# A change to a kernel

A Trainium2 kernel in raw Bass for eight cores. Each change is traced through the code before it is run; then its result is given, and at the end why.

## The inputs

From the reference program:

~~~python
D_MODEL = 1024
BATCH = 4
SEQ = 4096
DEPTH = 1
DEC_BATCH = 16
DEC_SEQ = 16
PAST_LEN = 4096
CHUNK = 64
D_MIX = D_MODEL
D_POOL = D_MIX // 2
D_CONV = D_MIX - D_POOL
POOL_WINDOWS = (2, 4, 8, 16)
N_POOL_GROUPS = len(POOL_WINDOWS)
POOL_GROUP = D_POOL // N_POOL_GROUPS
POOL_HIST = max(POOL_WINDOWS) - 1
CONV_WIDTH = 31
CONV_HIST = CONV_WIDTH - 1
D_IN = 2 * D_POOL + 3 * D_CONV
RMS_EPS = 1e-6
LN_EPS = 1e-5
kernel_name = "hymba_pool_conformer_stream"
def setup_inputs(seed: int = 0) -> dict:
    key = jax.random.key(seed)
    ks = jax.random.split(key, 16)
    f32 = jnp.float32
    nrm = lambda k, s: jax.random.normal(k, s, f32)
    return {
        'x_prompt': nrm(ks[0], (BATCH, SEQ, D_MODEL)),
        'x_sample': nrm(ks[1], (DEC_BATCH, DEC_SEQ, D_MODEL)),
        'cache_pool': nrm(ks[2], (DEPTH, DEC_BATCH, POOL_HIST, D_POOL)),
        'cache_conv': 0.5 * nrm(ks[3], (DEPTH, DEC_BATCH, CONV_HIST, D_CONV)),
        'norm_g': 1.0 + 0.05 * nrm(ks[4], (DEPTH, D_MODEL)),
        'w_in': nrm(ks[5], (DEPTH, D_MODEL, D_IN)) * D_MODEL ** -0.5,
        'pool_mix': nrm(ks[6], (DEPTH, N_POOL_GROUPS, POOL_GROUP, POOL_GROUP)) * POOL_GROUP ** -0.5,
        'pool_scale': 1.0 + 0.1 * nrm(ks[7], (DEPTH, D_POOL)),
        'dw_w': nrm(ks[8], (DEPTH, CONV_WIDTH, D_CONV)) * CONV_WIDTH ** -0.5,
        'dw_b': 0.02 * nrm(ks[9], (DEPTH, D_CONV)),
        'ln_g': 1.0 + 0.05 * nrm(ks[10], (DEPTH, D_CONV)),
        'ln_b': 0.02 * nrm(ks[11], (DEPTH, D_CONV)),
        'pw_w': nrm(ks[12], (DEPTH, D_CONV, D_CONV)) * D_CONV ** -0.5,
        'pw_b': 0.02 * nrm(ks[13], (DEPTH, D_CONV)),
        'w_out': nrm(ks[14], (DEPTH, D_MIX, D_MODEL)) * D_MIX ** -0.5,
        'final_g': 1.0 + 0.05 * nrm(ks[15], (D_MODEL,)),
    }
~~~

## The kernel

This version passes the check below. Parts that the changes do not touch are left out, as marked.

~~~python
import functools
from contextlib import ExitStack
import numpy as np
import concourse.bass as bass
import concourse.mybir as mybir
from concourse.bass_utils import run_bass_kernel_spmd
F32 = mybir.dt.float32
BF16 = mybir.dt.bfloat16
ALU = mybir.AluOpType
AF = mybir.ActivationFunctionType
class Sched:
    def __init__(self, nc):
        self.nc = nc
        self.ops = []
        self.last_w = {}
        self.readers = {}
        self.last_dma = {}
        self.cur_batch = {}
        self.batch_last = {}
        self.over = []
    def op(self, eng, fn, reads=(), writes=(), dma=None, batch=None):
        idx = len(self.ops)
        deps = set()
        for k in reads:
            if k in self.last_w:
                deps.add(self.last_w[k])
        for k in writes:
            if k in self.last_w:
                deps.add(self.last_w[k])
            deps.update(self.readers.get(k, ()))
            if k not in self.last_w:
                for new, olds in self.over:
                    if k.startswith(new):
                        for old in olds:
                            if old in self.last_w:
                                deps.add(self.last_w[old])
                            deps.update(self.readers.get(old, ()))
        same_batch = (batch is not None and self.cur_batch.get(dma) == batch)
        if dma is not None and dma in self.last_dma and not same_batch:
            deps.add(self.last_dma[dma])
        deps.discard(idx)
        self.ops.append(dict(eng=eng, fn=fn, deps=deps, dma=dma, batch=batch))
        if batch is not None:
            self.cur_batch[dma] = batch
            self.batch_last[(dma, batch)] = idx
        if dma is not None:
            self.last_dma[dma] = idx
        for k in writes:
            self.last_w[k] = idx
            self.readers[k] = set()
        for k in reads:
            self.readers.setdefault(k, set()).add(idx)
        return idx
    def emit(self, stack):
# ... lines 55 to 67 left out
        for i, o in enumerate(ops):
            need = {}
            for d in o['deps']:
                if ops[d]['batch'] is not None:
                    if o['batch'] == ops[d]['batch'] and o['dma'] == ops[d]['dma']:
                        continue
                    d = self.batch_last[(ops[d]['dma'], ops[d]['batch'])]
                sd = ops[d]['stream']
                if sd == 'pe' and o['eng'] == 'pe' and o['dma'] is None:
                    continue
                if sd not in need or pos[d] > pos[need[sd]]:
# ... lines 79 to 98 left out
        for st in cnt:
            nm = ('d_' + st[1]) if isinstance(st, tuple) else ('e_' + st)
            sems[st] = stack.enter_context(nc.semaphore(nm))
        nwait = 0
        for i, o in enumerate(ops):
            e = engs[o['eng']]
            ws = list(o['waits'])
            attach = ws.pop() if (ws and o['fn'] is not None) else None
            for d in ws:
                e.wait_ge(sems[ops[d]['stream']], val[d])
# ... lines 109 to 120 left out
NPH = 16
NQ = 4
TAU = 128
VT = 130
UT = 129
WINS = (2, 4, 8, 16)
NTAP = 31
NG = 64
GCH = 8
NCHUNK = 8
EPS_RMS = 1e-6
EPS_LN = 1e-5
NPP = 153
NHG = 4
NXA = 8
def build_program():
    nc = bass.Bass("TRN2", target_bir_lowering=False)
    def din(name, shape):
        return nc.dram_tensor(name, list(shape), F32, kind="ExternalInput").ap()
    def dout(name, shape):
        return nc.dram_tensor(name, list(shape), F32, kind="ExternalOutput").ap()
# ... lines 142 to 151 left out
    rows_d = din("rows", (1, 512))
    wt_d = din("wtab", (128, NCHUNK, 384))
    pp_d = din("pp", (128, NPP))
    id_d = din("ident", (128, 128))
# ... lines 156 to 158 left out
    vd_d = nc.dram_tensor("vdram", [NQ, 512, 4 * VT], BF16, kind="Internal").ap()
    base = (nc.sbuf_base + 63) // 64 * 64
    top = nc.sbuf_usable_end
    with ExitStack() as st:
        def at(off, name, shape, dt):
            n = 1
            for s_ in shape[1:]:
                n *= s_
            n *= 2 if dt == BF16 else 4
            off = (off + 31) // 32 * 32
            assert base + off + n <= top, (name, base + off + n, top)
            return nc.alloc_sbuf_tensor_at(name, list(shape), dt, offset=base + off), off + n
# ... lines 171 to 178 left out
        z_vs = o
        VS, o = at(o, "VS", (128, NG, VT), BF16)
        STG = {}
        for i, m in enumerate((8, 9, 10, 11)):
            STG[m], z = at(16384 + 4096 * i, "STG%d" % m, (128, 1024), F32)
        for i, m in enumerate((0, 4, 1, 5)):
            STG[m], z = at(z_win + 24576 + 4096 * i, "STG%d" % m, (128, 1024), F32)
        for i, m in enumerate((2, 6, 3, 7)):
            STG[m], z = at(z_vs + 4096 * i, "STG%d" % m, (128, 1024), F32)
        MIXC = [None, None]
        MIXC[0], z = at(z_vs, "MIXC0", (128, 4, 512), BF16)
        MIXC[1], z = at(z, "MIXC1", (128, 4, 512), BF16)
        assert z <= o
        z_u = o
        U, o = at(o, "U", (128, 4, NPH, UT), F32)
        CO, z = at(z_u, "CO", (128, NPH, 512), F32)
        assert z <= o
        z_a = o
        XA = []
        for k in range(4):
            t, o = at(o, "XA%d" % k, (128, 1024), F32)
            XA.append(t)
        HG = []
        for k in range(NHG):
            t, o = at(o, "HG%d" % k, (128, 1024), BF16)
            HG.append(t)
        THH, o = at(o, "THH", (128, 4, 64), F32)
        SGPH, o = at(o, "SGPH", (128, 4, 32), F32)
        PRODS, o = at(o, "PRODS", (128, 2, 16, NTAP), F32)
        PSA, o = at(o, "PSA", (128, 2, 32), F32)
        ONE, o = at(o, "ONE", (1, 128), F32)
        PSB, o = at(o, "PSB", (128, 2, 32), F32)
        PL, z = at(z_a, "PL", (128, 4, NPH, TAU), BF16)
        z_p = z
        PA, z = at(z, "PA", (128, NPH, UT), F32)
        PB, z = at(z, "PB", (128, NPH, UT), F32)
        o = max(o, z)
        SGC = [None, None]
        SGC[0], z = at(z_p, "SGC0", (128, 4, 512), F32)
        SGC[1], z = at(z, "SGC1", (128, 4, 512), F32)
        assert z <= o
        z_v = o
        VST = [None, None]
        VST[0], o = at(o, "VST0", (128, 4, 4, VT), BF16)
        VST[1], o = at(o, "VST1", (128, 4, 4, VT), BF16)
        TH = [None, None]
        TH[0], o = at(o, "TH0", (128, 512), F32)
        TH[1], o = at(o, "TH1", (128, 512), F32)
        SGP = [None] * 4
        SGP[2], z = at(z_v, "SGP2", (128, 512), F32)
        SGP[3], z = at(z, "SGP3", (128, 512), F32)
        SGP[0], z = at(o - 4096, "SGP0", (128, 512), F32)
        SGP[1], z = at(z, "SGP1", (128, 512), F32)
        assert z <= o
        LNOT, z = at(z_v, "LNOT", (128, 4, 512), BF16)
        LNZH, z = at(z, "LNZH", (32, 512), F32)
        ST, z = at(z, "ST", (128, 540), F32)
        assert z <= o - 4096
        assert z <= o
        z_w = o
        WT = [None] * 4
        for k in range(3):
            WT[k], o = at(o, "WT%d" % k, (128, 24, 128), BF16)
        z = z_w
        for k in range(4, NXA):
            t, z = at(z, "XA%d" % k, (128, 1024), F32)
            XA.append(t)
        XR = [None] * 4
        z = z_w
        for k in range(4):
            XR[k], z = at(z, "XR%d" % k, (128, 1024), F32)
        assert z <= o
        GB, z = at(o, "GB", (128, 1024), F32)
        WT[3], o = at(o, "WT3", (128, 24, 128), BF16)
        WTAB = [None, None]
        WTAB[0], o = at(o, "WTAB0", (128, 24, 16), F32)
        WTAB[1], o = at(o, "WTAB1", (128, 24, 16), F32)
        FGB, z = at(z_win + 24576, "FGB", (128, 1024), F32)
        ID32, o = at(o, "ID32", (128, 128), F32)
        IDB, o = at(o, "IDB", (128, 128), BF16)
        PP, o = at(o, "PP", (128, NPP), F32)
        o = (o + 31) // 32 * 32
        NEGH, o = at(o, "NEGH", (128, 4), F32)
        STAT, o = at(o, "STAT", (128, 72), F32)
        BNS, o = at(o, "BNS", (128, 17, 6), F32)
        MV, o = at(o, "MV", (128, 17, 2), F32)
        RLN, o = at(o, "RLN", (128, 17), F32)
        NMR, o = at(o, "NMR", (128, 17), F32)
        o = (o + 31) // 32 * 32
        IOT, o = at(o, "IOT", (128, 16), F32)
        CNT, o = at(o, "CNT", (128, 16), F32)
        INV, o = at(o, "INV", (128, 4, 16), F32)
        T16, o = at(o, "T16", (128, 16), F32)
        V32T, o = at(o, "V32T", (128, 4, 32), F32)
        VH, o = at(o, "VH", (128, 4, 16, 2), BF16)
        XH, o = at(o, "XH", (64, 1024), F32)
        HTH, o = at(o, "HTH", (128, 8, 64), BF16)
        US, o = at(o, "US", (128, 4, 2, 32), F32)
        VS32, o = at(o, "VS32", (128, 4, 2, 48), F32)
        PLS, o = at(o, "PLS", (128, 4, 32), BF16)
        PMW, o = at(o, "PMW", (128, 4, 128), BF16)
        z = 2048
        SGCH, o = at(o, "SGCH", (128, 4, 32), F32)
        COS, o = at(o, "COS", (128, 4, 32), F32)
        MIXPH, o = at(o, "MIXPH", (128, 4, 32), BF16)
        MIXCH, z = at(z, "MIXCH", (128, 4, 32), BF16)
        LNOTH, z = at(z, "LNOTH", (128, 4, 32), BF16)
        o_end = o
        PSB_ = [st.enter_context(nc.psum_tensor("PS%d" % s, [128, 512], F32)) for s in range(8)]
        PSH = [p.bitcast(BF16)[:] for p in PSB_]
        S = Sched(nc)
        k_win = ['WIN%d' % m for m in range(12)]
        k_u = ['U%dq%d' % (c, q) for c in range(4) for q in range(4)] + ['U%dh' % c for c in range(4)]
        k_a = ['XA%d' % k for k in range(NXA)] + ['HG%d' % k for k in range(NHG)] + ['PSA', 'PSB', 'PRS', 'ONE'] + \
            ['THH%d' % c for c in range(4)] + ['SGPH%d' % c for c in range(4)]
        k_v = ['VST%dc%d' % (s, c) for s in range(2) for c in range(4)] + ['VST0h', 'VST1h', 'TH0', 'TH1']
        k_w = ['WT%d_%d' % (s, j) for s in range(4) for j in range(8)]
        k_v0 = ['VST0c%d' % c for c in range(4)] + ['VST0h']
        k_v1 = ['VST1c%d' % c for c in range(4)] + ['VST1h']
        k_h0 = ['HT%d' % p for p in range(4)]
        for p in range(8, 16):
            S.over.append(('HT%d' % p, ['STG%d' % m for m in (8, 9, 10, 11)]))
        for m in (12, 16):
            S.over.append(('WIN%d' % m, ['STG%d' % i for i in (0, 4, 1, 5)]))
        for q in range(4):
            S.over.append(('VS%d' % q, ['STG%d' % i for i in (2, 6, 3, 7)]))
        for new, olds in (
                ('WOUT', k_win), ('PWW', k_win), ('DWB', k_win),
                ('MIXC', ['VS%d' % q for q in range(4)]), ('CO', k_u),
                ('PL', k_a), ('PA', k_a), ('PB', k_a), ('SGC', ['PA', 'PB']),
                ('SGP0', ['TH0']), ('SGP1', ['TH1']), ('SGP2', k_v0), ('SGP3', k_v0),
                ('LNOT', k_v0 + ['SGP2', 'SGP3']), ('LNZH', k_v0 + k_v1), ('XR', k_w),
                ('WT0_', ['XA%d' % k for k in range(4, NXA)]), ('WT1_', ['XA%d' % k for k in range(4, NXA)]),
                ('WT2_', ['XA%d' % k for k in range(4, NXA)]), ('WT3_', ['GB']), ('STO', k_v1),
                ('FGB', ['WIN12']),
                ('JUNKB', k_h0),
                ('MIXCH', k_h0), ('THLNO', k_h0), ('T16', [])):
            S.over.append((new, olds))
        held = set()
        cnt = dict(ps=0, hg=0, th=0, sgp=0, lt=0)
        def psum():
            while cnt['ps'] % 8 in held:
                cnt['ps'] += 1
            i = cnt['ps'] % 8
            cnt['ps'] += 1
            return i, 'PS%d' % i
        def r3(ap, a):
            return ap.rearrange("p (a b) -> p a b", a=a)
        def load(dst, src, key, chan, eng='sp', extra=()):
            S.op(eng, lambda e: e.dma_start(out=dst, in_=src), writes=[key] + list(extra), dma=chan)
        def act(out, in_, func, reads, writes, **kw):
            S.op('act', lambda e: e.activation(out=out, in_=in_, func=func, **kw), reads=reads, writes=writes)
        def tt(out, a, b, op, reads, writes, eng='dve'):
            S.op(eng, lambda e: e.tensor_tensor(out=out, in0=a, in1=b, op=op), reads=reads, writes=writes)
        def ts(out, a, s1, op0, reads, writes, s2=None, op1=None, eng='dve'):
            if op1 is None:
                S.op(eng, lambda e: e.tensor_scalar(out=out, in0=a, scalar1=s1, scalar2=None, op0=op0),
                     reads=reads, writes=writes)
            else:
                S.op(eng, lambda e: e.tensor_scalar(out=out, in0=a, scalar1=s1, scalar2=s2, op0=op0, op1=op1),
                     reads=reads, writes=writes)
        def stt(out, a, s, b, op0, op1, reads, writes):
            S.op('dve', lambda e: e.scalar_tensor_tensor(out=out, in0=a, scalar=s, in1=b, op0=op0, op1=op1),
                 reads=reads, writes=writes)
        def mm(out, lhsT, rhs, start, stop, reads, writes):
            S.op('pe', lambda e: e.matmul(out, lhsT=lhsT, rhs=rhs, start=start, stop=stop),
                 reads=reads, writes=writes)
        def tr(out, in_, ident, reads, writes):
            S.op('pe', lambda e: e.transpose(out=out, in_=in_, identity=ident), reads=reads, writes=writes)
        MU, MVB, MVA, MGP, MGC = 8, 0, 4, 12, 16
        wkey = {}
        def load_win(lo, hi, chan):
            for m in range(lo, hi):
                wkey[m] = 'WIN%d' % lo
            S.op('pool', lambda e: e.dma_start(out=WIN[:, lo:hi, :],
                                               in_=win_d[:, lo:hi].rearrange("p m k c -> p m (k c)")),
                 writes=['WIN%d' % lo], dma=chan)
        def stage_win(m, eng):
            load(STG[m][:], win_d[:, m].rearrange("p k c -> p (k c)"), 'STG%d' % m, 'w%d' % m, eng)
        def cast_win(m, eng):
            wkey[m] = 'WIN%d' % m
            S.op(eng, lambda e: e.tensor_copy(out=WIN[:, m, :], in_=STG[m][:]), reads=['STG%d' % m],
                 writes=['WIN%d' % m])
        def wk(m, k):
            return WIN[:, m, k * 128:(k + 1) * 128]
        xt_d = xp_d.rearrange("(t p) d -> p t d", p=NPH)
        def load_x(p, eng='sp'):
            s = p % NXA
            load(XA[s][:], xt_d[p], 'XA%d' % s, 'xa%d' % s, eng)
        def gain():
            S.op('dve', lambda e: e.memset(ONE[:], 1.0), writes=['ONE'])
            for hf in range(2):
                b, bk = psum()
                mm(PSB_[b][:], ONE[:], XH[0:1, hf * 512:(hf + 1) * 512], True, True, ['ONE', 'GROW'], [bk])
                S.op('dve', lambda e, b=b, hf=hf: e.tensor_copy(out=GB[:, hf * 512:(hf + 1) * 512], in_=PSB_[b][:]),
                     reads=[bk], writes=['GB'])
        hg_of = {}
        def stat(i, kind):
            c = i * 4 + kind
            return STAT[:, c:c + 1], 'ST%d' % c
        def rms(i, xt, xk, a, npart, junk, junkk):
            ss, ssk = stat(i, a)
            rs, rsk = stat(i, a + 1)
            S.op('act', lambda e: e.activation(out=junk, in_=xt, func=AF.Square, scale=1.0 / 32.0,
                                               accum_out=ss[0:npart, :]),
                 reads=[xk, 'STAT'], writes=[ssk, junkk])
            ts(ss[0:npart, :], ss[0:npart, :], EPS_RMS, ALU.add, [ssk], [ssk])
            tt(rs[0:npart, :], ss[0:npart, :], NEGH[0:npart, 0:1], ALU.pow, [ssk, 'NEGH', 'STAT'], [rsk], eng='pool')
            return rs, rsk
        def pre(p):
            n = 64 if p == 'h' else 128
            i = 16 if p == 'h' else p
            xt = XH[0:64, :] if p == 'h' else XA[p % NXA][:]
            xk = 'XH' if p == 'h' else 'XA%d' % (p % NXA)
            h = cnt['hg'] % NHG
            cnt['hg'] += 1
            rs, rsk = rms(i, xt, xk, 0, n, HG[h][0:n, :], 'HG%d' % h)
            hg_of[p] = h
            stt(HG[h][0:n, :], xt, rs[0:n, :], GB[0:n, :], ALU.mult, ALU.mult, [xk, rsk, 'GB'], ['HG%d' % h])
        def trans(p):
            n = 64 if p == 'h' else 128
            h = hg_of[p]
            b, bk = psum()
            for k in range(8):
                tr(PSH[b][:, k * n:(k + 1) * n], HG[h][0:n, k * 128:(k + 1) * 128], IDB[0:n, 0:n],
                   ['HG%d' % h, 'IDB'], [bk])
            if p == 'h':
                act(HTH[:], r3(PSH[b][:, 0:512], 8), AF.Copy, [bk], ['HTH'])
            else:
                q, pq = p // 4, p % 4
                act(HT[:, q, :, pq * 128:(pq + 1) * 128], r3(PSH[b], 8), AF.Copy, [bk], ['HT%d' % p])
        def proj(q, m):
            b, bk = psum()
            if q == 'h':
                n = 64 if m < 12 else 32
                for k in range(8):
                    mm(PSB_[b][:, 0:n], wk(m, k), HTH[:, k, 0:n], k == 0, k == 7, [wkey[m], 'HTH'], [bk])
            else:
                hk = ['HT%d' % (4 * q + j) for j in range(4)]
                for k in range(8):
                    mm(PSB_[b][:], wk(m, k), HT[:, q, k, :], k == 0, k == 7, [wkey[m]] + hk, [bk])
            return PSB_[b], bk
        def u_unit(q, c):
            acc, bk = proj(q, MU + c)
            if q == 'h':
                act(US[:, c, :, 16:32], r3(acc[:, 0:32], 2), AF.Copy, [bk], ['USn%d' % c])
                act(U[:, c, :, 0:1], acc[:, 32:64].rearrange("p (a b) -> p a b", b=2)[:, :, 1:2], AF.Copy,
                    [bk], ['U%dh' % c])
            else:
                act(U[:, c, 4 * q:4 * q + 4, 1:UT], r3(acc[:], 4), AF.Copy, [bk], ['U%dq%d' % (c, q)])
        def u_tiles(q):
            bs = [psum() for _ in range(4)]
            held.update(b for b, _ in bs)
            def tile(j, cs=(0, 1, 2, 3)):
                for c in cs:
                    for k in range(8):
                        mm(PSB_[bs[c][0]][:, j * 128:(j + 1) * 128], wk(MU + c, k),
                           HT[:, q, k, j * 128:(j + 1) * 128], k == 0, k == 7, [wkey[MU + c], 'HT%d' % (4 * q + j)],
                           [bs[c][1]])
            def out():
                for c in range(4):
                    act(U[:, c, 4 * q:4 * q + 4, 1:UT], r3(PSB_[bs[c][0]][:], 4), AF.Copy, [bs[c][1]],
                        ['U%dq%d' % (c, q)])
                    held.discard(bs[c][0])
            return tile, out
        def v_unit(q, c):
            acc, bk = proj(q, MVB + c)
            if q == 'h':
                act(THH[:, c, :], acc[:, 0:64], AF.Tanh, [bk], ['THH%d' % c], scale=0.5)
                acc2, bk2 = proj(q, MVA + c)
                stt(VS32[:, c, :, 32:48], r3(THH[:, c, 0:32], 2), 1.0, r3(acc2[:, 0:32], 2), ALU.add, ALU.mult,
                    [bk2, 'THH%d' % c], ['VSn%d' % c])
                stt(VH[:, c, :, :], THH[:, c, 32:64].rearrange("p (a b) -> p a b", b=2), 1.0,
                    acc2[:, 32:64].rearrange("p (a b) -> p a b", b=2), ALU.add, ALU.mult,
                    [bk2, 'THH%d' % c], ['VH%d' % c])
                return
            t = cnt['th'] % 2
            cnt['th'] += 1
            act(TH[t][:], acc[:], AF.Tanh, [bk], ['TH%d' % t], scale=0.5)
            acc2, bk2 = proj(q, MVA + c)
            s = q % 2
            th3, ac3 = r3(TH[t][:], 4), r3(acc2[:], 4)
            stt(VST[s][:, c, :, 2:VT], th3, 1.0, ac3, ALU.add, ALU.mult, [bk2, 'TH%d' % t], ['VST%dc%d' % (s, c)])
            v32 = V32T[:, c, :].rearrange("p (t a) -> p a t", t=2)[:, 4 * q:4 * q + 4, :]
            stt(v32, th3[:, :, 126:128], 1.0, ac3[:, :, 126:128], ALU.add, ALU.mult,
                [bk2, 'TH%d' % t], ['V32T%d_%d' % (q, c)])
        def v_halo(q):
            s = q % 2
            S.op('pool', lambda e: e.tensor_copy(out=VST[s][:, :, :, 0:2], in_=VH[:, :, 4 * q:4 * q + 4, :]),
                 reads=['VH%d' % c for c in range(4)], writes=['VST%dh' % s])
        def v_shuffle(q):
            s = q % 2
            S.op('sp', lambda e: e.dma_start(
                out=vd_d[q].rearrange("(c p) x -> p c x", p=128), in_=VST[s][:].rearrange("p c a x -> p c (a x)")),
                reads=['VST%dc%d' % (s, c) for c in range(4)] + ['VST%dh' % s], writes=['VD%d' % q], dma='vw%d' % s)
            S.op('sp', lambda e: e.dma_start(
                out=VS[32 * q:32 * q + 32, :, :],
                in_=vd_d[q].rearrange("(g j) (a x) -> (j a) g x", j=8, a=4)),
                reads=['VD%d' % q], writes=['VS%d' % q], dma='vr%d' % s)
        def add(out, a, b, rd, wr):
            tt(out, a, b, ALU.add, rd, wr)
        def pool_init():
            for t, k in ((PA, 'PA'), (PB, 'PB')):
                S.op('dve', lambda e, t=t: e.memset(t[:, :, 0:1], 0.0), writes=[k])
        def pool_group(c):
            uk = ['U%dq%d' % (c, q) for q in range(4)] + ['U%dh' % c]
            u3 = U[:, c]
            bufs = [(PA[:], 'PA'), (PB[:], 'PB')]
            items = []
            src, sk = u3, uk
            k = 1
            def level(dst, dk, src, sk, k):
                add(dst[:, k:16, :], src[:, k:16, :], src[:, 0:16 - k, :], sk, [dk])
                add(dst[:, 0:k, 1:UT], src[:, 0:k, 1:UT], src[:, 16 - k:16, 0:TAU], sk, [dk])
            def last(src, sk):
                stt(PL[:, c, :, :], src[:, :, 1:UT], 1.0 / WINS[c], u3[:, :, 1:UT], ALU.mult, ALU.subtract,
                    sk + uk, ['PL%d' % c])
                tt(T16[:], src[:, :, 1:2].rearrange("p a b -> p (a b)"), INV[:, c, :], ALU.mult,
                   sk + ['INV%d' % c], ['T16'])
                tt(PL[:, c, :, 0:1].rearrange("p a b -> p (a b)"), T16[:],
                   u3[:, :, 1:2].rearrange("p a b -> p (a b)"), ALU.subtract, ['T16'] + uk, ['PL%d' % c])
            n = 0
            while k < WINS[c]:
                dst, dk = bufs[n % 2]
                n += 1
                items.append(functools.partial(level, dst, dk, src, sk, k))
                src, sk = dst, [dk]
                k *= 2
            items.append(functools.partial(last, src, sk))
            return items
        def pool_sample():
            for m, w in enumerate(WINS):
                uk = ['USn%d' % m, 'USh%d' % m]
                us = US[:, m]
                src, sk = us, uk
                bufs = [(PSA, 'PSA'), (PSB, 'PSB')]
                k = 1
                n = 0
                lo = 16 - (w - 1)
                while k < w:
                    dst, dk = bufs[n % 2]
                    n += 1
                    lo += k
                    add(dst[:, :, lo:32], src[:, :, lo:32], src[:, :, lo - k:32 - k], sk, [dk])
                    src, sk = dst, [dk]
                    k *= 2
                assert lo == 16
                stt(r3(PLS[:, m, :], 2), src[:, :, 16:32], 1.0 / w, us[:, :, 16:32], ALU.mult, ALU.subtract,
                    sk + uk, ['PLS%d' % m])
        def gp_unit(q, c):
            acc, bk = proj(q, MGP + c)
            b, pk = psum()
            if q == 'h':
                act(SGPH[:, c, :], acc[:, 0:32], AF.Silu, [bk], ['SGPH%d' % c])
                mm(PSB_[b][:, 0:32], PMW[:, c, :], PLS[:, c, :], True, True, ['PMW', 'PLS%d' % c], [pk])
                stt(MIXPH[:, c, :], PSB_[b][:, 0:32], PP[:, c:c + 1], SGPH[:, c, :], ALU.mult, ALU.mult,
                    [pk, 'PP', 'SGPH%d' % c], ['MIXPH%d' % c])
                return
            s = cnt['sgp'] % 4
            cnt['sgp'] += 1
            act(SGP[s][:], acc[:], AF.Silu, [bk], ['SGP%d' % s])
            plq = PL[:, c, 4 * q:4 * q + 4, :].rearrange("p a b -> p (a b)")
            mm(PSB_[b][:], PMW[:, c, :], plq, True, True, ['PMW', 'PL%d' % c], [pk])
            stt(plq, PSB_[b][:], PP[:, c:c + 1], SGP[s][:], ALU.mult, ALU.mult,
                [pk, 'PP', 'SGP%d' % s], ['MIXP%d_%d' % (q, c)])
        def load_wt(ch):
            load(WTAB[ch % 2][:].rearrange("p a b -> p (a b)"), wt_d[:, ch, :], 'WTAB%d' % (ch % 2),
                 'wtab%d' % (ch % 2))
        def build_wt(ch, js=range(8)):
            s = ch % 4
            for j in js:
                act(WT[s][:, :, j * 16:(j + 1) * 16], WTAB[ch % 2][:], AF.Copy, ['PP', 'WTAB%d' % (ch % 2)],
                    ['WT%d_%d' % (s, j)], scale=PP[:, 13 + j:14 + j])
            if 7 in js and ch + 2 < NCHUNK:
                load_wt(ch + 2)
        vsk = ['VS%d' % q for q in range(4)]
        def conv_chunk(ch):
            s = ch % 4
            for hf in range(2):
                b, bk = psum()
                for gl in range(4):
                    g = ch * 8 + hf * 4 + gl
                    for bb in range(3):
                        mm(PSB_[b][:, gl * 128:(gl + 1) * 128], VS[:, g, 2 - bb:2 - bb + 128],
                           WT[s][:, (hf * 4 + gl) * 3 + bb, :], bb == 0, bb == 2,
                           vsk + ['WT%d_%d' % (s, j) for j in range(8)], [bk])
                c0 = (ch * 8 + hf * 4) * 8
                tt(CO[:, :, c0:c0 + 32], PSB_[b][:].rearrange("p (c t) -> p t c", t=16),
                   DWB[:, c0:c0 + 32].unsqueeze(1).to_broadcast([128, 16, 32]),
                   ALU.add, [bk, 'DWB'], ['CO%d_%d' % (ch, hf)])
        cok = ['CO%d_%d' % (ch, hf) for ch in range(8) for hf in range(2)]
        def conv_sample(cs):
            for c in cs:
                dw = PP[:, 21 + 31 * c:21 + 31 * c + 31]
                for s in range(2):
                    row = VS32[:, c, s, 2:33]
                    win = bass.AP(row.tensor, row.offset, [list(row.ap[0]), [1, 16], [1, NTAP]])
                    tt(PRODS[:, s], win, dw.unsqueeze(1).to_broadcast([128, 16, NTAP]), ALU.mult,
                       ['VSn%d' % c, 'VSh%d' % c, 'PP'], ['PRS'])
                S.op('dve', lambda e, c=c: e.tensor_reduce(
                    out=COS[:, c, :], in_=PRODS[:].rearrange("p s t k -> p (s t) k"),
                    axis=mybir.AxisListType.X, op=ALU.add),
                    reads=['PRS'], writes=['CS%d' % c])
                ts(COS[:, c, :], COS[:, c, :], 0.5, ALU.mult, ['CS%d' % c, 'PP'], ['CS%d' % c],
                   s2=PP[:, 4 + c:5 + c], op1=ALU.add)
        def ln_stats(q):
            for p in range(4 * q, 4 * q + 4):
                S.op('dve', lambda e, p=p: e.bn_stats(out=BNS[:, p, :], in_=CO[:, p, :]),
                     reads=cok, writes=['BNS%d' % p])
            for p in range(4 * q, 4 * q + 4):
                S.op('dve', lambda e, p=p: e.bn_aggr(out=MV[:, p, :], in_=BNS[:, p, :]),
                     reads=['BNS%d' % p], writes=['MV%d' % q])
            ln_rs(4 * q, 4, 128, 'MV%d' % q, 'RLN%d' % q, 'NMR%d' % q)
        def ln_rs(i, w, n, mk, rk, nk):
            rs, nm = RLN[0:n, i:i + w], NMR[0:n, i:i + w]
            ts(rs, MV[0:n, i:i + w, 1:2].rearrange("p a b -> p (a b)"), EPS_LN, ALU.add, [mk], [rk])
            tt(rs, rs, NEGH[0:n, 0:w], ALU.pow, [rk, 'NEGH'], [rk], eng='pool')
            stt(nm, MV[0:n, i:i + w, 0:1].rearrange("p a b -> p (a b)"), -1.0, rs, ALU.mult, ALU.mult, [mk, rk], [nk])
        def ln_apply_p(q, pq):
            p = 4 * q + pq
            act(CO[:, p, :], CO[:, p, :], AF.Identity, cok + ['RLN%d' % q, 'NMR%d' % q], ['CZ%d' % p],
                scale=RLN[:, p:p + 1], bias=NMR[:, p:p + 1])
        def ln_apply(q):
            for pq in range(4):
                ln_apply_p(q, pq)
        def lno_trans(q):
            for c in range(4):
                b, bk = psum()
                for pq in range(4):
                    tr(PSB_[b][:, pq * 128:(pq + 1) * 128], CO[:, 4 * q + pq, c * 128:(c + 1) * 128], ID32[:],
                       ['CZ%d' % (4 * q + pq), 'ID32'], [bk])
                act(LNOT[:, c, :], PSB_[b][:], AF.Silu, [bk, 'PP'], ['LNOT%d' % c],
                    scale=PP[:, 145 + c:146 + c], bias=PP[:, 149 + c:150 + c])
        def ln_h():
            b, bk = psum()
            for c in range(4):
                tr(PSB_[b][0:32, c * 128:(c + 1) * 128], COS[:, c, :], ID32[:], ['CS%d' % c, 'ID32'], [bk])
            S.op('dve', lambda e: e.bn_stats(out=BNS[0:32, 16, :], in_=PSB_[b][0:32, :]), reads=[bk], writes=['BNS16'])
            S.op('dve', lambda e: e.bn_aggr(out=MV[0:32, 16, :], in_=BNS[0:32, 16, :]), reads=['BNS16'],
                 writes=['MVh'])
            ln_rs(16, 1, 32, 'MVh', 'RLNh', 'NMRh')
            act(LNZH[:], PSB_[b][0:32, :], AF.Identity, [bk, 'RLNh', 'NMRh'], ['LNZH'],
                scale=RLN[0:32, 16:17], bias=NMR[0:32, 16:17])
        def lno_trans_h():
            b, bk = psum()
            for c in range(4):
                tr(PSB_[b][:, c * 32:(c + 1) * 32], LNZH[:, c * 128:(c + 1) * 128], ID32[0:32, 0:32],
                   ['LNZH', 'ID32'], [bk])
            for c in range(4):
                act(LNOTH[:, c, :], PSB_[b][:, c * 32:(c + 1) * 32], AF.Silu, [bk, 'PP'], ['THLNO'],
                    scale=PP[:, 145 + c:146 + c], bias=PP[:, 149 + c:150 + c])
        def pw(q):
            s = q if q == 'h' else q % 2
            n = 32 if q == 'h' else 512
            src = LNOTH if q == 'h' else LNOT
            for m in range(4):
                b, bk = psum()
                for c in range(4):
                    mm(PSB_[b][:, 0:n], PWW[:, c, m * 128:(m + 1) * 128], src[:, c, 0:n], c == 0, c == 3,
                       ['PWW', 'THLNO' if q == 'h' else 'LNOT%d' % c], [bk])
                dst = MIXCH[:, m, :] if q == 'h' else MIXC[s][:, m, :]
                sg = SGCH[:, m, :] if q == 'h' else SGC[s][:, m, :]
                stt(dst, PSB_[b][:, 0:n], PP[:, 8 + m:9 + m], sg, ALU.add, ALU.mult,
                    [bk, 'PP', ('SGCH_%d' % m if q == 'h' else 'SGC%s_%d' % (s, m))], [('MIXCH_%d' % m if q == 'h' else 'MIXC%s_%d' % (s, m))] )
        def gc_unit(q, m):
            acc, bk = proj(q, MGC + m)
            if q == 'h':
                act(SGCH[:, m, :], acc[:, 0:32], AF.Silu, [bk], ['SGCH_%d' % m])
            else:
                act(SGC[q % 2][:, m, :], acc[:], AF.Silu, [bk], ['SGC%d_%d' % (q % 2, m)])
        def load_xr(p):
            s = p % 4
            load(XR[s][:], xt_d[p], 'XR%d' % s, 'xr%d' % s, 'sp')
        def out_mm(p, nh):
            b, bk = psum()
            n = 32 if p == 'h' else 128
            for e_ in range(8):
# ... lines 656 to 664 left out
                mm(PSB_[b][0:n, :], lh, WOUT[:, e_, nh * 512:(nh + 1) * 512], e_ == 0, e_ == 7, [lk, 'WOUT'], [bk])
            xr, xk = (XH[0:32, :], 'XH') if p == 'h' else (XR[p % 4][:], 'XR%d' % (p % 4))
            tt(xr[:, nh * 512:(nh + 1) * 512], PSB_[b][0:n, :], xr[:, nh * 512:(nh + 1) * 512], ALU.add,
               [bk, xk], [xk])
        def fin(p):
            n = 32 if p == 'h' else 128
            i = 16 if p == 'h' else p
            xr, xk = (XH[0:32, :], 'XH') if p == 'h' else (XR[p % 4][:], 'XR%d' % (p % 4))
            return rms(i, xr, xk, 2, n, JUNKB[0:n, :], 'JUNKB')
        def fin2(p, rs, rsk):
            n = 32 if p == 'h' else 128
            xr, xk = (XH[0:32, :], 'XH') if p == 'h' else (XR[p % 4][:], 'XR%d' % (p % 4))
            stt(xr, xr, rs[0:n, :], FGB[0:n, :], ALU.mult, ALU.mult, [xk, rsk, 'FGB'], [xk])
            if p == 'h':
                S.op('sp', lambda e: e.dma_start(out=ys_d, in_=xr), reads=[xk], writes=['o_ys'], dma='st_s')
            else:
                S.op('sp', lambda e: e.dma_start(
                    out=yp_d.rearrange("(t p) d -> p t d", p=NPH)[p], in_=xr),
                    reads=[xk], writes=['o_yp%d' % p], dma='st%d' % (p % 4))
        def cache_in():
            load(US[:].rearrange("p c s t -> p (c s t)"), cpool_d, 'USh0', 'c_sta', 'sp',
                 ['USh%d' % c for c in range(1, 4)] + ['USn%d' % c for c in range(4)])
            load(VS32[:].rearrange("p c s t -> p (c s t)"), cconv_d, 'VSh0', 'c_stb', 'sp',
                 ['VSh%d' % c for c in range(1, 4)] + ['VSn%d' % c for c in range(4)])
            vh = ['VSh%d' % c for c in range(4)]
            ts(VS32[:], VS32[:], 2.0, ALU.mult, vh, vh + ['VSn%d' % c for c in range(4)], eng='pool')
        def state_out():
            def put(a, shape, src, scale, reads, key):
                n = 1
                for s_ in shape:
                    n *= s_
                dst = ST[:, a:a + n]
                dst = dst.rearrange("p (c t) -> p c t", c=4) if len(shape) == 2 else \
                    dst.rearrange("p (c s t) -> p c s t", c=4, s=2)
                if scale is None:
                    S.op('pool', lambda e: e.tensor_copy(out=dst, in_=src), reads=reads, writes=[key])
                else:
                    ts(dst, src, scale, ALU.mult, reads, [key], eng='pool')
            put(60, (4, 2, 15), US[:, :, :, 17:32], None, ['USn%d' % c for c in range(4)], 'STO1')
            put(300, (4, 2, 30), VS32[:, :, :, 18:48], 0.5,
                ['VSn%d' % c for c in range(4)] + ['VSh%d' % c for c in range(4)], 'STO3')
            put(0, (4, 15), U[:, :, 1:16, TAU:UT].rearrange("p c a b -> p c (a b)"), None,
                ['U%dq%d' % (c, q) for c in range(4) for q in range(4)], 'STO0')
            put(180, (4, 30), V32T[:, :, 2:32], 0.5, ['V32T%d_%d' % (q, c) for c in range(4) for q in range(4)], 'STO2')
            S.op('sp', lambda e: e.dma_start(out=st_d, in_=ST[:]), reads=['STO%d' % i for i in range(4)],
                 writes=['o_st'], dma='st_a')
        JUNKB = at(0, "JUNKB", (128, 1024), BF16)[0]
        S.op('pool', lambda e: e.memset(NEGH[:], -0.5), writes=['NEGH'])
        S.op('pool', lambda e: e.memset(STAT[:], 0.0), writes=['STAT'])
        S.op('pool', lambda e: e.iota(IOT[:], [[1, 16]], base=0, channel_multiplier=0,
                                      allow_small_or_imprecise_dtypes=True), writes=['IOT'])
        load(XH[0:1, :], ng_d, 'GROW', 'c_gb')
        load_x(0)
        load(ID32[:], id_d, 'ID32', 'c_id', 'act')
        stage_win(8, 'sp')
        stage_win(9, 'sp')
        load_x(1)
        stage_win(10, 'sp')
        stage_win(11, 'sp')
        load_x(2)
        load_x(3)
        for m in (0, 4, 1, 5, 2, 6):
            stage_win(m, 'sp')
        load_x(4)
        load_x(5)
        stage_win(3, 'sp')
        stage_win(7, 'sp')
        load_x(6)
        load_x(7)
        S.op('dve', lambda e: e.tensor_copy(out=IDB[:], in_=ID32[:]), reads=['ID32'], writes=['IDB'])
        gain()
        utile, uout = u_tiles(0)
        pre(0)
        cast_win(8, 'dve')
        cast_win(9, 'dve')
        trans(0)
        pre(1)
        utile(0, (0, 1))
        cast_win(10, 'dve')
        cast_win(11, 'dve')
        trans(1)
        pre(2)
        utile(0, (2, 3))
        trans(2)
        pre(3)
        utile(1)
        trans(3)
        utile(2)
        utile(3)
        uout()
        load_x(8)
        load_x(9)
        load(XH[:], xh_d, 'XH', 'c_xh', 'sp', ['GROW'])
        load_x(10)
        load_x(11)
        S.op('sp', lambda e: e.dma_start(out=PP[:], in_=pp_d), writes=['PP'], dma='c_pp')
        for m in (0, 4, 1, 5, 2, 6):
            cast_win(m, 'pool')
        v_unit(0, 0)
        v_unit(0, 1)
        pre(4)
        v_unit(0, 2)
        pre(5)
        cast_win(3, 'pool')
        cast_win(7, 'pool')
        utile, uout = u_tiles(1)
        trans(4)
        utile(0)
        trans(5)
        utile(1)
        pre(6)
        v_unit(0, 3)
        pre(7)
        trans(6)
        utile(2)
        trans(7)
        utile(3)
        uout()
        cache_in()
        for p in range(12, 16):
            load_x(p)
        pre(8)
        v_unit(1, 0)
        pre(9)
        v_unit(1, 1)
        pre('h')
        trans(8)
        pre(10)
        v_unit(1, 2)
        trans(9)
        trans('h')
        pre(11)
        v_unit('h', 0)
        v_unit('h', 1)
        v_unit(1, 3)
        v_unit('h', 2)
        v_unit('h', 3)
        v_halo(0)
        v_shuffle(0)
        v_halo(1)
        v_shuffle(1)
        S.op('pool', lambda e: e.dma_start(out=PMW[:], in_=pmw_d), writes=['PMW'], dma='wpm')
        load_win(12, 16, 'wgp')
        load_win(16, 20, 'wgc')
        trans(10)
        pre(12)
        trans(11)
        pre(13)
        u_unit(2, 0)
        u_unit(2, 1)
        trans(12)
        pre(14)
        u_unit(2, 2)
        trans(13)
        pre(15)
        u_unit(2, 3)
        for c in range(4):
            u_unit('h', c)
        load_wt(0)
        load_wt(1)
        trans(14)
        trans(15)
        pool_sample()
        ts(CNT[:], IOT[:], PP[:, 12:13], ALU.add, ['IOT', 'PP'], ['CNT'], s2=1.0, op1=ALU.add)
        for m, w in enumerate(WINS):
            ts(INV[:, m, :], CNT[:], float(w), ALU.min, ['CNT'], ['INV%d' % m])
            S.op('dve', lambda e, m=m: e.reciprocal(out=INV[:, m, :], in_=INV[:, m, :]),
                 reads=['INV%d' % m], writes=['INV%d' % m])
        conv_sample((0, 1))
        for c in (3, 2, 1, 0):
            u_unit(3, c)
            if c < 2:
                for i in (c, c + 2):
                    gp_unit('h', i)
                    gc_unit('h', i)
        conv_sample((2, 3))
        pool_init()
        pg = iter([x for c in (3, 2, 1, 0) for x in pool_group(c)])
        def pooling(n):
            for _ in range(n):
                f = next(pg, None)
                if f is not None:
                    f()
        pooling(1)
        v_halo(2)
        for c in range(4):
            v_unit(2, c)
            build_wt(c // 2, range(4 * (c % 2), 4 * (c % 2) + 4))
            pooling(1)
        v_shuffle(2)
        v_halo(3)
        for c in range(4):
            v_unit(3, c)
            build_wt(2 + c // 2, range(4 * (c % 2), 4 * (c % 2) + 4))
            pooling(1)
        v_shuffle(3)
        state_out()
        load(DWB[:], rows_d[0:1, :].partition_broadcast(128), 'DWB', 'c_sta')
        for q in range(4):
            gp_unit(q, 3)
            pooling(1)
        for q in range(4):
            gp_unit(q, 2)
            pooling(1)
        pooling(20)
        S.op('pool', lambda e: e.dma_start(out=PWW[:], in_=pww_d), reads=['VS3'], writes=['PWW'], dma='wpm')
        S.op('pool', lambda e: e.dma_start(out=WOUT[:], in_=wout_d), reads=['VS3'], writes=['WOUT'], dma='wgp')
        ch = 0
        for c in (1, 0):
            for q in range(4):
                conv_chunk(ch)
                gp_unit(q, c)
                if ch + 4 < NCHUNK:
                    build_wt(ch + 4)
                ch += 1
        load(FGB[:], fg_d.partition_broadcast(128), 'FGB', 'c_stb')
        for p in range(4):
            load_xr(p)
        ln_stats(0)
        for m in range(4):
            gc_unit(0, m)
        ln_apply(0)
        ln_h()
        ln_stats(1)
        for m in range(3):
            gc_unit(1, m)
        lno_trans(0)
        gc_unit(1, 3)
        pw(0)
        ln_apply_p(1, 0)
# ... lines 895 to 897 left out
        def fin_pend():
            fin2(*pend)
            if pend[0] != 'h' and pend[0] + 4 < NPH:
                load_xr(pend[0] + 4)
        for q in range(4):
            for pq in range(4):
# ... lines 904 to 909 left out
                if q < 2:
                    gc_unit(q + 2, pq)
                if p == 1:
                    lno_trans_h()
                if p == 2:
                    pw('h')
                if pq == 1 and q < 3:
                    lno_trans(q + 1)
                if pq == 2 and q < 3:
                    pw(q + 1)
                if q < 3 and pq == 0:
                    ln_apply_p(q + 1, 3)
                if q < 2 and pq == 1:
                    ln_stats(q + 2)
                if q < 2 and pq >= 2:
                    ln_apply_p(q + 2, pq - 2)
                if q < 2 and pq == 3:
                    ln_apply_p(q + 2, 2)
            if q == 1:
# ... lines 929 to 940 left out
_CACHE = {}
def _get_program():
    if 'nc' not in _CACHE:
        _CACHE['nc'], _CACHE['info'] = build_program()
    return _CACHE['nc']
def _pack_pp(inp, pos0):
    pp = np.zeros((128, NPP), np.float32)
    def col4(v):
        return np.ascontiguousarray(np.asarray(v, np.float32).reshape(4, 128).T)
# ... lines 950 to 957 left out
    pp[:, 149:153] = col4(inp['ln_b'][0])
    pp[:, 21:145] = dw.T.reshape(4, 128, NTAP).transpose(1, 0, 2).reshape(128, 4 * NTAP)
    return pp
def _wtab(dw):
    w = np.zeros((512, 96), np.float32)
    w[:, 32:32 + NTAP] = np.asarray(dw, np.float32).T
    r = np.arange(128)
    s = 4 * (r // 32) + r % 4
# ... lines 966 to 969 left out
    k = 30 + s[:, None, None] - p[None, None, :] - 16 * b[None, :, None]
    ch = 8 * g[None, :] + j[:, None]
    t = w[ch[:, :, None, None], 32 + k[:, None, :, :]]
    return np.ascontiguousarray(t.reshape(128, NCHUNK, 384))
def _channels(cache, width, at):
    out = np.zeros((128, 4, 2, width), np.float32)
    n = cache.shape[1]
    out[:, :, :, at:at + n] = cache.transpose(2, 0, 1).reshape(4, 128, 2, n).transpose(1, 0, 2, 3)
    return out.reshape(128, 8 * width)
def _rows(a, *dims):
    return a.reshape((128, 4) + dims).transpose(2, 3, 1, 0).reshape(dims + (512,))
# ... lines 981 to 998 left out
        wtab=_wtab(inp['dw_w'][0]),
# ... lines 1000 to 1035 left out
~~~

## The check

Each version is built for the chip and then run in the instruction-level simulator with its race detector on. The run must end, and the outputs must be finite and agree with the reference within bounds. A version can fail by a data race, a semaphore race, a deadlock, NaN or inf, wrong values, a read of memory that it has not written, or a refusal by the build. The simulator fills memory that was never written with NaN and refuses most reads of bytes that still belong to an earlier tile.

## Change 1, to the kernel above

~~~diff
--- before.py
+++ after.py
@@ -203,8 +203,6 @@
             t, o = at(o, "HG%d" % k, (128, 1024), BF16)
             HG.append(t)
         THH, o = at(o, "THH", (128, 4, 64), F32)
-        SGPH, o = at(o, "SGPH", (128, 4, 32), F32)
-        PRODS, o = at(o, "PRODS", (128, 2, 16, NTAP), F32)
         PSA, o = at(o, "PSA", (128, 2, 32), F32)
         ONE, o = at(o, "ONE", (1, 128), F32)
         PSB, o = at(o, "PSB", (128, 2, 32), F32)
@@ -232,7 +230,7 @@
         assert z <= o
         LNOT, z = at(z_v, "LNOT", (128, 4, 512), BF16)
         LNZH, z = at(z, "LNZH", (32, 512), F32)
-        ST, z = at(z, "ST", (128, 540), F32)
+        ST, z = at(max(z, z_v + 6144), "ST", (128, 540), F32)
         assert z <= o - 4096
         assert z <= o
         z_w = o
@@ -249,10 +247,13 @@
             XR[k], z = at(z, "XR%d" % k, (128, 1024), F32)
         assert z <= o
         GB, z = at(o, "GB", (128, 1024), F32)
+        z = o
         WT[3], o = at(o, "WT3", (128, 24, 128), BF16)
-        WTAB = [None, None]
-        WTAB[0], o = at(o, "WTAB0", (128, 24, 16), F32)
-        WTAB[1], o = at(o, "WTAB1", (128, 24, 16), F32)
+        PRODS, z = at(z, "PRODS", (128, 2, 16, NTAP), F32)
+        WTAB = [None] * 4
+        for k in range(3):
+            WTAB[k], o = at(o, "WTAB%d" % k, (128, 24, 16), F32)
+        WTAB[3], z = at(z_v + 4160, "WTAB3", (128, 24, 16), F32)
         FGB, z = at(z_win + 24576, "FGB", (128, 1024), F32)
         ID32, o = at(o, "ID32", (128, 128), F32)
         IDB, o = at(o, "IDB", (128, 128), BF16)
@@ -280,6 +281,7 @@
         z = 2048
         SGCH, o = at(o, "SGCH", (128, 4, 32), F32)
         COS, o = at(o, "COS", (128, 4, 32), F32)
+        SGPH, o = at(o, "SGPH", (128, 4, 32), F32)
         MIXPH, o = at(o, "MIXPH", (128, 4, 32), BF16)
         MIXCH, z = at(z, "MIXCH", (128, 4, 32), BF16)
         LNOTH, z = at(z, "LNOTH", (128, 4, 32), BF16)
@@ -289,8 +291,8 @@
         S = Sched(nc)
         k_win = ['WIN%d' % m for m in range(12)]
         k_u = ['U%dq%d' % (c, q) for c in range(4) for q in range(4)] + ['U%dh' % c for c in range(4)]
-        k_a = ['XA%d' % k for k in range(NXA)] + ['HG%d' % k for k in range(NHG)] + ['PSA', 'PSB', 'PRS', 'ONE'] + \
-            ['THH%d' % c for c in range(4)] + ['SGPH%d' % c for c in range(4)]
+        k_a = ['XA%d' % k for k in range(NXA)] + ['HG%d' % k for k in range(NHG)] + ['PSA', 'PSB', 'ONE'] + \
+            ['THH%d' % c for c in range(4)]
         k_v = ['VST%dc%d' % (s, c) for s in range(2) for c in range(4)] + ['VST0h', 'VST1h', 'TH0', 'TH1']
         k_w = ['WT%d_%d' % (s, j) for s in range(4) for j in range(8)]
         k_v0 = ['VST0c%d' % c for c in range(4)] + ['VST0h']
@@ -307,9 +309,9 @@
                 ('MIXC', ['VS%d' % q for q in range(4)]), ('CO', k_u),
                 ('PL', k_a), ('PA', k_a), ('PB', k_a), ('SGC', ['PA', 'PB']),
                 ('SGP0', ['TH0']), ('SGP1', ['TH1']), ('SGP2', k_v0), ('SGP3', k_v0),
-                ('LNOT', k_v0 + ['SGP2', 'SGP3']), ('LNZH', k_v0 + k_v1), ('XR', k_w),
+                ('LNOT', k_v0 + ['SGP2', 'SGP3']), ('WTAB3', k_v1), ('LNZH', k_v0 + k_v1 + ['WTAB3']), ('XR', k_w),
                 ('WT0_', ['XA%d' % k for k in range(4, NXA)]), ('WT1_', ['XA%d' % k for k in range(4, NXA)]),
-                ('WT2_', ['XA%d' % k for k in range(4, NXA)]), ('WT3_', ['GB']), ('STO', k_v1),
+                ('WT2_', ['XA%d' % k for k in range(4, NXA)]), ('WT3_', ['GB', 'PRS']), ('PRS', ['GB']), ('STO', k_v1),
                 ('FGB', ['WIN12']),
                 ('JUNKB', k_h0),
                 ('MIXCH', k_h0), ('THLNO', k_h0), ('T16', [])):
@@ -541,16 +543,15 @@
             mm(PSB_[b][:], PMW[:, c, :], plq, True, True, ['PMW', 'PL%d' % c], [pk])
             stt(plq, PSB_[b][:], PP[:, c:c + 1], SGP[s][:], ALU.mult, ALU.mult,
                 [pk, 'PP', 'SGP%d' % s], ['MIXP%d_%d' % (q, c)])
+        wslot = (0, 1, 2, 0, 1, 2, 3, 0)
         def load_wt(ch):
-            load(WTAB[ch % 2][:].rearrange("p a b -> p (a b)"), wt_d[:, ch, :], 'WTAB%d' % (ch % 2),
-                 'wtab%d' % (ch % 2))
+            i = wslot[ch]
+            load(WTAB[i][:].rearrange("p a b -> p (a b)"), wt_d[:, ch, :], 'WTAB%d' % i, 'wtab%d' % i)
         def build_wt(ch, js=range(8)):
-            s = ch % 4
+            s, i = ch % 4, wslot[ch]
             for j in js:
-                act(WT[s][:, :, j * 16:(j + 1) * 16], WTAB[ch % 2][:], AF.Copy, ['PP', 'WTAB%d' % (ch % 2)],
+                act(WT[s][:, :, j * 16:(j + 1) * 16], WTAB[i][:], AF.Copy, ['PP', 'WTAB%d' % i],
                     ['WT%d_%d' % (s, j)], scale=PP[:, 13 + j:14 + j])
-            if 7 in js and ch + 2 < NCHUNK:
-                load_wt(ch + 2)
         vsk = ['VS%d' % q for q in range(4)]
         def conv_chunk(ch):
             s = ch % 4
@@ -767,77 +768,71 @@
         pre(5)
         cast_win(3, 'pool')
         cast_win(7, 'pool')
+        trans(4)
+        trans(5)
+        v_unit(0, 3)
+        pre(6)
+        pre(7)
+        for p in range(12, 14):
+            load_x(p)
         utile, uout = u_tiles(1)
-        trans(4)
+        trans(6)
         utile(0)
-        trans(5)
         utile(1)
-        pre(6)
-        v_unit(0, 3)
-        pre(7)
-        trans(6)
+        pre(8)
+        trans(7)
+        pre(9)
+        for p in range(14, 16):
+            load_x(p)
+        cache_in()
         utile(2)
-        trans(7)
         utile(3)
         uout()
-        cache_in()
-        for p in range(12, 16):
-            load_x(p)
-        pre(8)
+        trans(8)
+        pre('h')
         v_unit(1, 0)
-        pre(9)
+        trans(9)
+        pre(10)
+        pre(11)
         v_unit(1, 1)
-        pre('h')
-        trans(8)
-        pre(10)
-        v_unit(1, 2)
-        trans(9)
         trans('h')
-        pre(11)
+        trans(10)
+        pre(12)
+        pre(13)
         v_unit('h', 0)
         v_unit('h', 1)
-        v_unit(1, 3)
-        v_unit('h', 2)
-        v_unit('h', 3)
-        v_halo(0)
-        v_shuffle(0)
-        v_halo(1)
-        v_shuffle(1)
+        trans(11)
         S.op('pool', lambda e: e.dma_start(out=PMW[:], in_=pmw_d), writes=['PMW'], dma='wpm')
         load_win(12, 16, 'wgp')
         load_win(16, 20, 'wgc')
-        trans(10)
-        pre(12)
-        trans(11)
-        pre(13)
-        u_unit(2, 0)
-        u_unit(2, 1)
-        trans(12)
         pre(14)
-        u_unit(2, 2)
-        trans(13)
-        pre(15)
-        u_unit(2, 3)
+        v_unit('h', 2)
+        v_unit('h', 3)
         for c in range(4):
             u_unit('h', c)
+        v_halo(0)
+        v_shuffle(0)
+        u_unit(2, 0)
+        trans(12)
+        u_unit(2, 1)
+        pre(15)
+        trans(13)
+        u_unit(2, 2)
         load_wt(0)
         load_wt(1)
+        load_wt(2)
         trans(14)
+        u_unit(2, 3)
         trans(15)
+        v_unit(1, 2)
         pool_sample()
         ts(CNT[:], IOT[:], PP[:, 12:13], ALU.add, ['IOT', 'PP'], ['CNT'], s2=1.0, op1=ALU.add)
         for m, w in enumerate(WINS):
             ts(INV[:, m, :], CNT[:], float(w), ALU.min, ['CNT'], ['INV%d' % m])
             S.op('dve', lambda e, m=m: e.reciprocal(out=INV[:, m, :], in_=INV[:, m, :]),
                  reads=['INV%d' % m], writes=['INV%d' % m])
-        conv_sample((0, 1))
-        for c in (3, 2, 1, 0):
-            u_unit(3, c)
-            if c < 2:
-                for i in (c, c + 2):
-                    gp_unit('h', i)
-                    gc_unit('h', i)
-        conv_sample((2, 3))
+        u_unit(3, 3)
+        u_unit(3, 2)
         pool_init()
         pg = iter([x for c in (3, 2, 1, 0) for x in pool_group(c)])
         def pooling(n):
@@ -846,18 +841,33 @@
                 if f is not None:
                     f()
         pooling(1)
+        v_unit(1, 3)
+        v_halo(1)
+        v_shuffle(1)
+        pooling(1)
+        u_unit(3, 1)
+        u_unit(3, 0)
+        pooling(1)
         v_halo(2)
         for c in range(4):
             v_unit(2, c)
+            gp_unit('h', c)
+            gc_unit('h', c)
             build_wt(c // 2, range(4 * (c % 2), 4 * (c % 2) + 4))
+            if c % 2:
+                load_wt(3 + c // 2)
             pooling(1)
         v_shuffle(2)
         v_halo(3)
         for c in range(4):
             v_unit(3, c)
+            conv_sample((c,))
             build_wt(2 + c // 2, range(4 * (c % 2), 4 * (c % 2) + 4))
             pooling(1)
         v_shuffle(3)
+        load_wt(5)
+        load_wt(7)
+        load_wt(6)
         state_out()
         load(DWB[:], rows_d[0:1, :].partition_broadcast(128), 'DWB', 'c_sta')
         for q in range(4):
~~~

### Trace

1. The diff, in order.
- `SGPH` leaves the `z_a` region for a place after `COS`.
- `PRODS` leaves `z_a` for the start of `WT[3]`, where `GB` also lies.
- `ST` is pinned to at least `z_v + 6144`.
- `WTAB` becomes four slots: three in line, and `WTAB3` at `z_v + 4160`.
- `k_a` loses `PRS` and `SGPH*`; `S.over` gains rows for `WTAB3` and `PRS`, and its `LNZH` and `WT3_` rows are extended.
- `wslot` maps eight chunks to slots, and `build_wt` no longer loads.
- The main sequence is reordered: `trans`, `pre`, `load_x`, `cache_in`, `v_unit(1,2)`, `v_unit(1,3)`, the shuffles and `u_unit(3,*)`.
- `gp_unit('h', c)` and `gc_unit('h', c)` enter the `v_unit(2, c)` loop. `conv_sample((c,))` enters the `v_unit(3, c)` loop. Loads 2 to 7 become explicit.

2. The `z_a` region. XA0-3 take 16384 bytes, HG ends at 24576, THH at 25600, and PSA, ONE and PSB end at 26624. PL takes 16384, then PA and PB of 8256 each end at 32896. `o = max(o, z)` gives 32896 before and after (the old sum was 31104), so `z_v` does not move. `pool_sample` and the last THH use precede `pool_init`, and `k_a` still lists XA, HG, PSA, PSB, ONE and THH.

3. The `z_v` region. VST0 is 0..4160, VST1 4160..8320, TH0 and TH1 up to 12416. WTAB3 is 24*16*4 = 1536 bytes, so 4160..5696. SGP3 and LNOT end at 4096 and ST starts at 6144, so neither meets it. LNZH at 4096..6144 does. The `WTAB3` row waits for `k_v1`, whose readers include the `v_shuffle(3)` store. The `LNZH` row names `WTAB3`, whose readers are the chunk 6 builds. Both overlaps are covered.

4. WTAB slots. Loads 0, 1, 2 fill slots 0, 1, 2. In the `v_unit(2, c)` loop, `load_wt(3)` after c=1 refills slot 0 once chunk 0 has been built, and `load_wt(4)` after c=3 refills slot 1. Chunks 2 and 3 read slots 2 and 0. Then 5, 7 and 6 go to slots 2, 0 and 3. Builds 4 to 7 read 1, 2, 3, 0. Every load follows the last build of the old contents in traced order, and the reader sets give the wait.

5. HG slots with `NHG = 4`. pre(8) takes 0 after trans(4), pre(9) takes 1 after trans(5), pre('h') takes 2 after trans(6), pre(10) takes 3 after trans(7). pre(11) takes 0 after trans(8), pre(12) takes 1 after trans(9), pre(13) takes 2 after trans('h'), pre(14) takes 3 after trans(10), pre(15) takes 0 after trans(11). No slot is refilled before it is transposed. XA slots 4 to 7 are reloaded after pre(4) to pre(7).

6. PSUM. `u_tiles(1)` holds four banks while `trans(6)`, `trans(7)` and `trans(8)` at most take others; `psum()` skips `held`. `uout()` releases them. No new bank sharing appears.

7. VST reuse. `v_unit(1,3)`, `v_halo(1)` and `v_shuffle(1)` come before any `v_unit(3, c)`, and `v_shuffle(0)` comes before `v_unit(2, 0)`. `v_halo(0)` follows `v_unit('h', 3)`, so all VH keys are written. Pooling of group 3 starts after `u_unit(3,3)` and the four `u_unit('h', c)`. Group 1 items start only at the tenth call, after `u_unit(3,0)`.

8. Space. The in-line growth is one WTAB (1536) plus SGPH (512), 2048 bytes. The offsets left out at lines 171 to 178 keep the total from being formed exactly. If HT is 32768 bytes and WIN 40960, the end is about 212352, against 212992 for the 208 KiB that the Trainium skill's SBUF page calls usable. The `sbuf_base` value is not printed; nothing printed shows a refusal.

9. `PRODS`. It is 2*16*31*4 = 3968 bytes at `z_w + 18432`, the same start as `WT[3]` (6144 bytes, 24 rows of 256 bytes). PRODS covers WT3 rows 0 to 14 whole and bytes 0..127 of row 15. The first PRS write, in `conv_sample((0,))`, waits for GB's readers. Is every PRS write finished before WT3 is built?
- c=0: conv_sample 0, then WT2 j 0..3.
- c=1: conv_sample 1, then WT2 j 4..7.
- c=2: conv_sample 2, then `build_wt(3, range(0, 4))` writes WT3_0..3. Their first writes wait for PRS's readers.
- c=3: `conv_sample((3,))` writes PRODS again, then `build_wt(3, range(4, 8))`.

The c=3 write therefore lands on WT3_0..3, which are already built.

10. Does anything restore those bytes? Build j writes columns 16j..16j+15 of each row, so j 4..7 fills bytes 128..255 only. Bytes 0..127 of rows 0..15 keep products. Chunk 7 rewrites WT3 only after `conv_chunk(3)` has been traced. `conv_chunk(3)` reads `WT[3][:, (hf * 4 + gl) * 3 + bb, :]`, all 128 columns of rows 0..23, so it reads the damage.

11. Is this an unordered access first? `PRS` is already in `last_w` at c=3, so the `over` test is skipped and no dependency on WT3_0..3 is recorded. However, `v_unit(3, 3)` puts a Tanh on ScalarE after those builds, and its VectorE `stt` reads `TH%d` and waits for it. The Trainium skill's PSUM page calls both queues strict FIFO and says attached increments fire on completion. The PRODS write sits behind that `stt`, hence after the builds. WT3_4..7 are first writes and wait for PRS's last write and readers through `('WT3_', ['GB', 'PRS'])`; PE waits for WT3_7. The overwrite is ordered on every schedule. The pruning inside `emit` is left out, so a reported race remains possible but is not shown.

12. What does PE read? Each surviving fp32 product is read as two bf16 values. The upper half is an ordinary number. The lower half is 16 mantissa bits of a product of random fp32 values, and its exponent field is all ones about once in 256. Per partition 16 rows * 32 = 512 lower halves survive; over 128 partitions that is 65536, so about 256 elements are inf or NaN.

13. Such an element of the moving operand spoils its column for all 128 output rows, the contraction running over partitions. `CO` takes the column in `tt(CO[:, :, c0:c0 + 32], ...)`. `bn_stats` over `CO[:, p, :]` then gives a non-finite mean and variance, and `RLN` and `NMR` spread it over all 512 channels of that position. It goes on through `LNOT`, `pw` and `out_mm` to the prompt output.

14. Weighing. The slots, orders and other overlays of steps 2 to 7 hold. The certain fault is the fourth `conv_sample` writing PRODS over the built half of WT3. It is ordered, so corrupted data is likelier than a race report. The lower halves make the corruption non-finite rather than merely wrong. The forecast is NaN or inf, with plain wrong values or a race report as the lesser possibilities.

Verdict before the run: it produces NaN or inf (chance of passing: 3 in 100).

### Result

The version read memory that it had not written, or went out of bounds.

~~~text
RuntimeError: Attempt to read data for sbuf tensor WT3_105 (id: 68) accessed memory that's potentially conflicting with
  - PRODS_106 (line 170, 
~~~

## Trying a fix

Steps 9 to 11 found this fault: WT3_105 (id: 68) is the read tensor, PRODS_106 the conflicting one, with line 170 attached to PRODS before the message is cut. A repair must finish every PRODS use before the first WT3 build; reordering also keeps both overlays.

~~~diff
--- before.py
+++ after.py
@@ -862,5 +862,5 @@
         for c in range(4):
             v_unit(3, c)
-            conv_sample((c,))
+            conv_sample(((0,), (1,), (2, 3), ())[c])
             build_wt(2 + c // 2, range(4 * (c % 2), 4 * (c % 2) + 4))
             pooling(1)
~~~

Channels 2 and 3 now both run before `build_wt(3, range(0, 4))`, and the last call gets an empty tuple. The first write of each WT3 key therefore waits for the final PRODS write and reduction. No space, slot or semaphore is added. The risk is a second fault that the first one hid, in the WTAB3 overlay or the moved shuffles; their key rows appear complete, so a pass is likely. Chance of passing: 90 in 100.

The patched version passed the check.

The run confirms that the reordered version passes; it was not run on a chip. It shows neither that the hidden overlay risks named in the forecast are proven safe one by one, nor that this is the sole cure: "must finish every PRODS use" holds only while `PRODS` stays over `WT[3]`. The patch cures the fault and keeps both overlays, giving up the separate place of `conv_sample((3,))` after `v_unit(3, 3)`. Moving `PRODS` to bytes free throughout that loop would also remove the overwrite; this was not run.

## Why change 1 failed

The deciding rule is in the check's text: most reads of bytes that still belong to an earlier tile are refused. A wait would only order the late `PRODS` write; it would not restore the built bytes.

Before the change `PRODS` lay in the `z_a` region, away from `WT[3]`. `k_a` listed `PRS`, and both `conv_sample` calls came before `pool_init()`.

A chip would be harmed: by the code, the matmul would take fp32 products as bf16 values in its moving operand (not run).

The trace in hindsight. The cause was reached, but the predicted outcome was not: NaN or inf was forecast, and the simulator refused the read. Steps 9 and 10 decided the cause, and their byte counts hold.

Step 14 is false where it forecasts NaN or inf, with wrong values or a race report as the only alternatives: the check's text gives a refusal for most such reads, which comes before any value. Steps 12 and 13 describe values this run never produced.

Step 6 puts "`trans(8)`" inside the held span; it follows `uout()`, so only `trans(6)` and `trans(7)` take banks there.

Step 8's total of 212352 assumed sizes from left-out lines. The result settles space: the build went through. Step 11 leaned on the left-out `emit`; the message reports no race. The patched version passed with the slots and overlays of steps 2 to 7 unchanged.

To carry over. When a scratch buffer is overlaid on a tile that is built in parts, list every scratch write against the first partial build. A first-write-only overlap table, such as `S.over`, does not catch a later return to the scratch name, and this simulator then refuses most reads of the tile's overwritten bytes rather than passing on the values.
